# A change to a kernel

A Trainium2 kernel in raw Bass. Each change is traced through the code before it is run; then its result is given, and at the end why.

## The inputs

From the reference program:

~~~python
D_MODEL = 1024
BATCH = 1
SEQ = 1024
DEPTH = 2
D_MIX = D_MODEL
HEAD_DIM = 64
D_M = D_MIX // 4
M_HEADS = D_M // HEAD_DIM
M_CHUNK = 64
D_A = D_MIX // 4
A_HEADS = D_A // HEAD_DIM
IDX_HEADS = 4
IDX_DIM = 64
TOPK_MAX = 256
Q_BLOCK = 128
D_S = D_MIX // 2
S_HEADS = D_S // HEAD_DIM
S_GROUPS = 2
S_STATE = 128
S_CONV = 4
S_CHUNK = 64
CONV_DIM = D_S + 2 * S_GROUPS * S_STATE
ROPE_THETA = 500000.0
ROPE_DIM = HEAD_DIM // 4
D_FF = -(-8 * D_MODEL // (3 * 256)) * 256
EPS = 1e-6
N_IN = (4 * D_M + 2 * M_HEADS) + (3 * D_A + IDX_HEADS * IDX_DIM + IDX_DIM + IDX_HEADS) + (D_S + CONV_DIM + S_HEADS)
kernel_name = "hymba_style_mlstm_dsa_ssd_hybrid"
_drawn_inputs = setup_inputs
def setup_inputs(seed: int = 0) -> dict:
    key = jax.random.key(seed)
    ks = jax.random.split(key, 18)
    f32 = jnp.float32
    nrm = lambda k, shape, s: jax.random.normal(k, shape, f32) * s
    x = jax.random.normal(ks[0], (BATCH, SEQ, D_MODEL), f32)
    positions = jnp.broadcast_to(jnp.arange(SEQ, dtype=jnp.int32), (BATCH, SEQ))
    norm_w = 1.0 + nrm(ks[1], (DEPTH, 4, D_MODEL), 0.02)
    w_in = nrm(ks[2], (DEPTH, D_MODEL, N_IN), D_MODEL ** -0.5)
    i_bias = nrm(ks[3], (DEPTH, M_HEADS), 0.1)
    f_bias = jax.random.uniform(ks[4], (DEPTH, M_HEADS), f32, 3.0, 6.0)
    mlstm_gate_bias = jnp.concatenate([i_bias, f_bias], axis=-1)
    mlstm_norm_w = 1.0 + nrm(ks[5], (DEPTH, D_M), 0.02)
    conv_w = nrm(ks[6], (DEPTH, S_CONV, CONV_DIM), S_CONV ** -0.5)
    conv_b = nrm(ks[7], (DEPTH, CONV_DIM), 0.02)
    dt0 = jnp.exp(jax.random.uniform(ks[8], (DEPTH, S_HEADS), f32, math.log(1e-3), math.log(1e-1)))
    dt_bias = dt0 + jnp.log(-jnp.expm1(-dt0))
    a_log = jnp.log(jax.random.uniform(ks[9], (DEPTH, S_HEADS), f32, 1.0, 16.0))
    d_skip = 1.0 + nrm(ks[10], (DEPTH, S_HEADS), 0.1)
    ssd_norm_w = 1.0 + nrm(ks[11], (DEPTH, D_S), 0.02)
    w_out = nrm(ks[12], (DEPTH, D_MIX, D_MODEL), D_MIX ** -0.5)
    w_gate = nrm(ks[13], (DEPTH, D_MODEL, D_FF), D_MODEL ** -0.5)
    w_up = nrm(ks[14], (DEPTH, D_MODEL, D_FF), D_MODEL ** -0.5)
    w_down = nrm(ks[15], (DEPTH, D_FF, D_MODEL), D_FF ** -0.5)
    return {"x": x, "positions": positions, "norm_w": norm_w, "w_in": w_in,
            "mlstm_gate_bias": mlstm_gate_bias, "mlstm_norm_w": mlstm_norm_w,
            "conv_w": conv_w, "conv_b": conv_b, "dt_bias": dt_bias, "a_log": a_log,
            "d_skip": d_skip, "ssd_norm_w": ssd_norm_w, "w_out": w_out,
            "w_gate": w_gate, "w_up": w_up, "w_down": w_down}
def setup_inputs(seed=0):
    import zlib
    import numpy as np
    out = dict(_drawn_inputs(seed))
    spreads = {}
    factors = {}
    for name, (base, spread) in spreads.items():
        noise = np.random.default_rng([zlib.crc32(name.encode()), seed]).standard_normal(out[name].shape)
        drawn = base * np.exp(spread * noise) if base else spread * noise
        out[name] = __import__('jax').numpy.asarray(drawn.astype(out[name].dtype))
    for name, factor in factors.items():
        out[name] = (out[name] * factor).astype(out[name].dtype)
    return out
~~~

## The kernel

This version passes the check below. Parts that the changes do not touch are left out, as marked.

~~~python
from contextlib import ExitStack
import numpy as np
import concourse.bass as bass
from concourse import mybir
F32 = mybir.dt.float32
F32R = mybir.dt.float32r
F16 = mybir.dt.float16
U8 = mybir.dt.uint8
I32 = mybir.dt.int32
ACT = mybir.ActivationFunctionType
ALU = mybir.AluOpType
AX = mybir.AxisListType
P = 128
D = 1024
S = 1024
DEPTH = 2
KT = D // P
NT = S // P
PLACES = 3
assert (NT - 2) % PLACES == 0
HALF = 512
HD = 64
MH = 4
AH = 4
SH = 8
SG = 2
DFF = 2816
FB = DFF // 256
# ... lines 29 to 35 stand in the diff
C_AQ, C_AK, C_AV = 1032, 1288, 1544
C_IQ, C_IK, C_IW = 1800, 2056, 2120
# ... lines 38 to 40 left out
U_XBC, U_SZ, U_MO, U_MQ, U_MK, U_MV = 10, 18, 22, 24, 26, 28
N_PROJ = 30
UNIT_COL = {}
for _u0, _c0, _n in ((U_IQ, C_IQ, 2), (U_AK, C_AK, 2), (U_AV, C_AV, 2), (U_AQ, C_AQ, 2), (U_XBC, C_XBC, 8),
                     (U_SZ, C_SZ, 4), (U_MQ, C_MQ, 2), (U_MK, C_MK, 2), (U_MV, C_MV, 2), (U_MO, C_MO, 2)):
# ... lines 46 to 56 left out
        self.sem, self.per_layer = sem, per_layer
# ... lines 58 to 81 left out
def build(nc, x, positions, norm_w, w_in, gate_b, m_norm_w, conv_w, conv_b, dt_bias, a_log, d_skip, s_norm_w,
# ... lines 83 to 87 left out
    with ctx:
        def sb(name, shape, dt=F32, stack=ctx):
            return stack.enter_context(nc.sbuf_tensor(name, shape, dt))
# ... lines 91 to 95 left out
        ps = ctx.enter_context(nc.psum_tensor("ps", [P, 8, HALF], F32))
# ... lines 97 to 111 left out
        width = [(c + 1) * P for c in range(NT)]
# ... lines 113 to 115 left out
        gcol = mb("gcol", [P, NT, 4, MH])
        scol = mb("scol", [P, NT, 4, SH])
        iwc = mb("iwc", [P, NT, AH])
        decm = mb("decm", [P, 2, NT])
        decs = mb("decs", [P, SH, NT])
# ... lines 121 to 125 left out
        ak = ab("ak", [P, 2, S])
        aq = ab("aq", [P, 2, S])
# ... lines 128 to 135 left out
        tap = [ab(f"tap{k}", [P, S]) for k in range(4)]
        kth = ab("kth", [P, NT - 2])
# ... lines 138 to 197 left out
        pj = sig("pj", 4 * FB)
        half_pj = sig("half_pj", 2 * N_PROJ)
# ... lines 200 to 207 stand in the diff
        aux_free = [sig(f"aux_free{s}", (n_aux + 1 - s) // 2) for s in range(2)]
        bias_step = sig("bias_step", 1)
# ... lines 210 to 213 left out
        rope_p = sig("rope_p", 3 * 4)
        acc = sig("acc", NT * AH)
        masked = sig("masked", NT)
        selected = sig("selected", NT - 2)
        taps = sig("taps", 4 * 8)
        conv = sig("conv", 3 * 8)
# ... lines 220 to 238 left out
        with nc.Block() as block:
            @block.sync
            def _(sp):
                sp.dma_start(cst[:, :], table).then_inc(const_in.sem, 16)
                sp.dma_start(smr[:, :].bitcast(I32), positions.broadcast_to([P, S])).then_inc(const_in.sem, 16)
# ... lines 244 to 251 left out
            def _(v):
                ang, turns, half = tap[0], tap[1], tap[2]
                v.wait_ge(const_in.sem, 32)
                v.tensor_copy(ang[:, :], smr[:, :].bitcast(I32)).then_inc(rot_step.sem, 1)
# ... lines 256 to 258 left out
                v.tensor_scalar(turns[:, :], ang[:, :], float(1 / (2 * np.pi)), 12582912.0, ALU.mult, ALU.add).then_inc(rot_step.sem, 1)
                v.wait_ge(rot_step.sem, 3)
                v.tensor_scalar(turns[:, :], turns[:, :], 12582912.0, None, ALU.subtract).then_inc(rot_step.sem, 1)
                for i, part in enumerate(TWO_PI_PARTS):
                    v.wait_ge(rot_step.sem, 4 + i)
                    v.scalar_tensor_tensor(out=ang[:, :], in0=turns[:, :], scalar=-part, in1=ang[:, :],
                                           op0=ALU.mult, op1=ALU.add).then_inc(rot_step.sem, 1)
# ... lines 266 to 268 left out
                v.tensor_scalar(cosf[:, :], half[:, :], -2.0, 1.0, ALU.mult, ALU.add).then_inc(rot_step.sem, 1)
            @block.scalar
            def _(act):
                act.wait_ge(rot_step.sem, 8)
                act.activation(sinf[:, :], tap[0][:, :], ACT.Sin).then_inc(rot_act.sem, 1)
                act.activation(tap[2][:, :], tap[0][:, :], ACT.Sin, scale=0.5).then_inc(rot_act.sem, 1)
                act.wait_ge(rot_act.sem, 2)
                act.activation(tap[2][:, :], tap[2][:, :], ACT.Square).then_inc(rot_act.sem, 1)
        for L in range(DEPTH):
# ... lines 278 to 284 left out
            lg, pt, oatt = [iq[:, 0], iq[:, 1]], [ik[:, :], smw[:, :, :].rearrange("p k n -> p (k n)")], [cosf[:, 0:AH * HD], cosf[:, AH * HD:2 * AH * HD]]
            mx, nb, sm_, rs = 32, 36, 40, 48
            N_PAIRS = NT * AH
            cols_full = sig("cols_full", 3)
            cols_out = sig("cols_out", 3)
            pair01 = ps[:, 0:2, :].rearrange("p a b -> p (a b)")
            pair23 = ps[:, 2:4, :].rearrange("p a b -> p (a b)")
            c_clear = sig("c_clear", 4)
            c_qk = sig("c_qk", N_PAIRS)
            c_max = sig("c_max", N_PAIRS)
            c_bias = sig("c_bias", N_PAIRS)
            c_exp = sig("c_exp", N_PAIRS)
            c_turn = sig("c_turn", N_PAIRS)
            c_pt = sig("c_pt", N_PAIRS)
            c_pv = sig("c_pv", N_PAIRS)
            c_out = sig("c_out", 2 * NT)
            c_cat = sig("c_cat", NT)
# ... lines 302 to 307 stand in the diff
                def _(sp):
                    def x_tile(t):
                        if t >= 2:
                            sp.wait_ge(*aux_full[aux(("norm", t - 2))[0]](L, aux(("norm", t - 2))[1] + 1))
                        sp.dma_start(tap[t % 2][:, :], out[t * P:(t + 1) * P, :]).then_inc(xa_in[t % 2].sem, 16)
                    def unit(u):
                        if u >= 3:
                            sp.wait_ge(*w_lo(L, u - 1))
                        dst = tiles(raw[u % 2][:, :])
                        if u == U_IK:
                            for j in range(2):
                                sp.dma_start(dst[:, :, HD * j:HD * (j + 1)], row(L, w_in_v)[0, :, :, C_IK:C_IK + HD])\
                                  .then_inc(raw_in[u % 2].sem, 16)
                        else:
                            c0 = UNIT_COL[u]
                            sp.dma_start(dst, row(L, w_in_v)[0, :, :, c0:c0 + P]).then_inc(raw_in[u % 2].sem, 16)
# ... lines 324 to 349 left out
                def _(pool):
# ... lines 351 to 359 left out
                    def rotate(i):
                        u, dst = rope_tiles[i]
                        n = 3 * (i - 3)
                        pool.wait_ge(*evicted(u))
                        pool.tensor_tensor(dst, stage[u % 2][:, 3:], cosf[:, :], ALU.mult).then_inc(rope_p.sem, 1)
                        pool.wait_ge(*copied(("rope", i)))
                        pool.tensor_tensor(tap[3][:, :], tap[3][:, :], sinf[:, :], ALU.mult).then_inc(rope_p.sem, 1)
# ... lines 367 to 374 stand in the diff
                    lo(0)
                    lo(1)
                    for u in range(N_PROJ):
                        if u + 2 < N_PROJ:
# ... lines 379 to 383 left out
                    for c in range(KEPT):
# ... lines 385 to 388 left out
                def _(act):
                    def hi(u):
# ... lines 391 to 398 left out
                        act.activation(whi[u % 2][:, :], src, ACT.Copy).then_inc(w_hi.sem, 1)
                    def stat(t):
# ... lines 401 to 404 left out
                        act.activation(tap[2][:, :], tap[t % 2][:, :], ACT.Square, accum_out=small[:, s:s + 1]).then_inc(a_stat.sem, 1)
# ... lines 406 to 409 left out
                    def norm_hi(t):
                        s, n, bank = aux(("norm", t))
                        act.wait_ge(*aux_full[s](L, n + 1))
                        act.activation(act_hi[:, :, t * P:(t + 1) * P], tiles(bank), ACT.Copy).then_inc(a_hi.sem, 1)
                    def evac(u, half):
                        cols = slice(half * HALF, (half + 1) * HALF)
                        if u == U_SM:
                            act.wait_ge(*par_in(L, 16 * 13))
                            act.wait_ge(*projected(u, half))
                            act.activation(smr[:, cols], ps[:, half, :], ACT.Identity, bias=bcol[:, 0:1]).then_inc(half_ev.sem, 1)
                            return
                        v = u - 2
                        if half == 0:
                            if v in rope_of:
                                i = rope_of[v]
                                act.wait_ge(*(rope_v(L, 3 * i + 3) if i < 3 else rope_p(L, 3 * (i - 3) + 3)))
# ... lines 426 to 441 left out
                    def rope_copy(i):
                        s, n, bank = aux(("rope", i))
                        act.wait_ge(*aux_full[s](L, n + 1))
                        if i >= 1:
                            act.wait_ge(*(rope_v(L, 3 * i) if i <= 3 else rope_p(L, 3 * (i - 3))))
                        act.activation(tap[3][:, :], bank, ACT.Copy).then_inc(aux_free[s].sem, 1)
                    def columns(name, dst, src):
                        s, n, bank = aux(name)
                        act.wait_ge(*aux_full[s](L, n + 1))
                        act.activation(dst, src(bank), ACT.Copy).then_inc(aux_free[s].sem, 1)
# ... lines 452 to 454 left out
                    def conv_silu(u):
                        act.wait_ge(*conv(L, 3 * (u - U_XBC) + 3))
                        act.activation(stage[u % 2][:, 3:], tap[0][:, :], ACT.Silu).then_inc(csilu.sem, 1)
                        act.wait_ge(*csilu(L, u - U_XBC + 1))
                        spill_unit(u)
                    def conv_taps(u):
                        act.wait_ge(*evicted(u))
                        if u == U_XBC:
                            act.wait_ge(*copied("cw"))
                            act.wait_ge(*rope_p(L, 12))
                            act.wait_ge(*acc(L, NT * AH))
                        for k in range(4):
                            act.activation(tap[k][:, :], stage[u % 2][:, k:k + S], ACT.Identity,
                                           bias=convc[:, u - U_XBC, 4:5] if k == 3 else 0.0,
                                           scale=convc[:, u - U_XBC, k:k + 1]).then_inc(taps.sem, 1)
# ... lines 470 to 480 left out
                    def whole(u):
                        evac(u, 0)
                        evac(u, 1)
                        if u + 2 < N_PROJ:
                            hi(u + 2)
                    def relu(m):
                        s, n, bank = aux(("idx", m))
                        w = width[m // AH]
                        act.wait_ge(*aux_full[s](L, n + 1))
                        if m >= 2:
# ... lines 491 to 497 stand in the diff
                            rope_copy(rope_of[v])
                        if v in (U_AV, U_AV + 1):
                            columns(("av", v - U_AV), avr[:, :, P * (v - U_AV):P * (v - U_AV + 1)], tiles)
                    def exps(m):
                        c, h = divmod(m, AH)
# ... lines 503 to 505 left out
                        act.activation(lg[m % 2][:, 0:width[c]], lg[m % 2][:, 0:width[c]], ACT.Exp,
                                       bias=small[:, nb + m % 2:nb + m % 2 + 1], scale=HD ** -0.5,
                                       accum_out=small[:, sm_ + AH * (c % 2) + h:sm_ + AH * (c % 2) + h + 1]).then_inc(c_exp.sem, 1)
                    def turned_out(m):
# ... lines 510 to 512 left out
                        act.activation(pt[m % 2][:, 0:width[m // AH]],
                                       ps[:, 4:6, :].rearrange("p a b -> p (a b)")[:, 0:width[m // AH]],
                                       ACT.Copy).then_inc(c_pt.sem, 1)
                    def hi_rows(c):
                        act.wait_ge(*c_cat(L, c + 1))
                        dst = kept(c) if c < KEPT else act_hi[:, 2:4, c * P:(c + 1) * P]
                        act.activation(dst, tiles(ps[:, 6 + c % 2, 256:512]), ACT.Copy).then_inc(c_hi.sem, 1)
                    def kept_hi(c):
# ... lines 521 to 526 stand in the diff
                            turned_out(k - 2)
                        if k < N_PAIRS:
# ... lines 529 to 536 stand in the diff
                        if k == 11:
                            act.wait_ge(*rows_v(L, 2))
                            act.activation(t2, t1, ACT.Ln).then_inc(rows_a.sem, 1)
                        if k == 15:
                            act.wait_ge(*rows_v(L, 16))
                            act.activation(t1[32:36], t1[32:36], ACT.Exp).then_inc(rows_a.sem, 1)
                            act.activation(t1[64:68], t1[64:68], ACT.Exp).then_inc(rows_a.sem, 1)
                            act.activation(t1[96:100], t1[96:100], ACT.Exp, scale=-1.0).then_inc(rows_a.sem, 1)
                            act.activation(dec_row, dec_row, ACT.Exp).then_inc(rows_a.sem, 1)
                        if k == 17:
                            act.wait_ge(*rows_v(L, 22))
# ... lines 548 to 566 stand in the diff
                    whole(2)
                    rope_copy(0)
                    whole(3)
                    rope_copy(1)
                    evac(4, 0)
# ... lines 572 to 578 stand in the diff
                        relus(q + 1)
                        relus(q + 2)
                        evac(u, 1)
# ... lines 582 to 588 stand in the diff
                            conv_silu(u - 1)
                        if U_XBC <= u < U_XBC + 8:
                            conv_taps(u)
                        if u >= U_SZ:
# ... lines 593 to 599 stand in the diff
                        attend(k + 2)
                        evac(u, 1)
                        if u + 2 < N_PROJ:
                            hi(u + 2)
# ... lines 604 to 611 stand in the diff
                        act.sem_inc(act_fin.sem, 1)
                @block.tensor
                def _(pe):
                    def quarter(u, q):
                        half, s = q // 2, u % 2
                        if q == 0:
                            pe.wait_ge(*w_lo(L, u + 1))
                        if q % 2 == 0 and u >= 1:
                            pe.wait_ge(*evicted(u - 1, half))
                        wh, wl = tiles(whi[s][:, :]), tiles(wlo[s][:, :])
                        cols = slice(half * HALF, (half + 1) * HALF)
                        for k in range(4 * (q % 2), 4 * (q % 2) + 4):
                            for m, (w, a) in enumerate(((wh, act_hi), (wh, act_lo), (wl, act_hi))):
                                mm = pe.matmul(ps[:, half, :], w[:, k], a[:, k, cols],
                                               start=(k == 0 and m == 0), stop=(k == KT - 1 and m == 2))
                        if q % 2 == 1:
                            mm.then_inc(half_pj.sem, 1)
# ... lines 629 to 667 left out
                    def index(m):
                        c, h = divmod(m, AH)
                        s, bank = take(("idx", m))
                        q0 = HD * (h % 2)
                        for b0 in range(0, width[c], HALF):
                            b1 = min(b0 + HALF, width[c])
                            mm = pe.matmul(bank[:, b0:b1], iq[q0:q0 + HD, h // 2, c * P:(c + 1) * P],
# ... lines 675 to 681 stand in the diff
                            swap_halves(rope_of[v])
                        if v in (U_AV, U_AV + 1):
                            pe.wait_ge(*evicted(v))
                            turn(("av", v - U_AV), stage[v % 2][:, 3:])
                    def logits(m):
                        c, h = divmod(m, AH)
                        q = slice(HD * (h % 2), HD * (h % 2) + HD)
# ... lines 689 to 699 stand in the diff
                        c = m // AH
                        pe.wait_ge(*c_exp(L, m + 1))
                        if m >= 1:
                            pe.wait_ge(*c_pt(L, m))
                        for j in range(c + 1):
                            mm = pe.transpose(ps[:, 4 + j // 4, (j % 4) * P:(j % 4 + 1) * P], lg[m % 2][:, j * P:(j + 1) * P], ident)
                        mm.then_inc(c_turn.sem, 1)
                    def values(m):
                        c, h = divmod(m, AH)
# ... lines 709 to 711 left out
                        if h == 0 and c >= 2 + KEPT:
                            pe.wait_ge(*c_lo(L, c - 1 - KEPT))
# ... lines 714 to 717 left out
                    def cat_turn(c):
                        pe.wait_ge(*c_out(L, 2 * c + 2))
                        for i in range(2):
                            mm = pe.transpose(ps[:, 6 + c % 2, 256 + i * P:256 + (i + 1) * P], oatt[c % 2][:, i * P:(i + 1) * P], ident)
                        mm.then_inc(c_cat.sem, 1)
                    def row_columns(src):
                        for j in range(NT):
                            mm = pe.transpose(tiles(pair01)[:, j], src[:, j * P:(j + 1) * P], ident)
                        mm.then_inc(cols_full.sem, 1)
                    def attend(k):
                        if k >= 3:
                            values(k - 3)
                        if 2 <= k < N_PAIRS + 2:
                            turn_weights(k - 2)
                        if k < N_PAIRS:
# ... lines 733 to 747 stand in the diff
                                          start=True, stop=True)
                            for h in range(SH):
                                mm = pe.matmul(pair01[:, 16 + 8 * h:24 + 8 * h], cst[0:SH, K_SEL + P * h:K_SEL + P * (h + 1)], al_row,
                                               start=True, stop=True)
                            mm.then_inc(cols_full.sem, 1)
                    quarter(4, 0)
                    quarter(4, 1)
                    swap_halves(2)
# ... lines 756 to 774 stand in the diff
                def _(v):
                    v.wait_ge(*par_in(L, 16 * 13))
                    def normalise(t):
                        v.wait_ge(*a_stat(L, 3 * t + 3))
                        v.scalar_tensor_tensor(out=tap[t % 2][:, :], in0=tap[t % 2][:, :],
# ... lines 780 to 792 left out
                    for i in range(3):
                        u, dst = rope_tiles[i]
                        v.wait_ge(*evicted(u))
                        v.tensor_tensor(dst, stage[u % 2][:, 3:], cosf[:, :], ALU.mult).then_inc(rope_v.sem, 1)
                        v.wait_ge(*copied(("rope", i)))
                        v.tensor_tensor(tap[3][:, :], tap[3][:, :], sinf[:, :], ALU.mult).then_inc(rope_v.sem, 1)
                        v.wait_ge(*rope_v(L, 3 * i + 2))
                        v.tensor_tensor(dst, dst, tap[3][:, :], ALU.add).then_inc(rope_v.sem, 1)
                    v.wait_ge(*copied("iw"))
                    for m in range(NT * AH):
                        c, h = divmod(m, AH)
                        sc = score[:, sbase[c]:sbase[c] + width[c]]
                        v.wait_ge(*copied(("idx", m)))
# ... lines 806 to 808 left out
                        else:
                            v.wait_ge(*acc(L, m))
                            v.scalar_tensor_tensor(out=sc, in0=src, scalar=iwc[:, c, h:h + 1], in1=sc,
                                                   op0=ALU.mult, op1=ALU.add).then_inc(acc.sem, 1)
                    for c in range(NT):
                        diag = score[:, sbase[c] + c * P:sbase[c] + width[c]]
                        v.wait_ge(*acc(L, (c + 1) * AH))
                        v.tensor_tensor(diag, diag, cst[:, K_NEG:K_NEG + P], ALU.add).then_inc(masked.sem, 1)
                    v.wait_ge(*masked(L, NT))
                    for c in range(2):
                        n = score[:, sbase[c]:sbase[c] + width[c]]
# ... lines 820 to 823 left out
                    def maximum(m):
                        c, h = divmod(m, AH)
                        if h == 0 and c >= 2:
                            v.wait_ge(*selected(L, c - 1))
                        v.wait_ge(*c_qk(L, m + 1))
# ... lines 829 to 835 stand in the diff
                        v.tensor_scalar(small[:, nb + m % 2:nb + m % 2 + 1], small[:, mx + m % 2:mx + m % 2 + 1],
                                        -(HD ** -0.5), None, ALU.mult).then_inc(c_bias.sem, 1)
                    def rows_out(c):
                        v.wait_ge(*c_pv(L, AH * (c + 1)))
                        if c >= 2:
                            v.wait_ge(*c_cat(L, c - 1))
                        v.reciprocal(small[:, rs:rs + AH], small[:, sm_ + AH * (c % 2):sm_ + AH * (c % 2) + AH]).then_inc(c_out.sem, 1)
                        v.wait_ge(*c_out(L, 2 * c + 1))
                        v.tensor_tensor(heads(oatt[c % 2], HD), heads(ps[:, 6 + c % 2, 0:256], HD),
                                        small[:, rs:rs + AH].rearrange("p (h e) -> p h e", e=1).broadcast_to([P, AH, HD]),
                                        ALU.mult).then_inc(c_out.sem, 1)
                    def lo_rows(c):
                        v.wait_ge(*c_hi(L, c + 1))
                        v.tensor_tensor(act_lo[:, 2:4, c * P:(c + 1) * P], ps[:, 6 + c % 2, 256:512].rearrange("p (k n) -> p k n", n=P),
# ... lines 850 to 897 left out
                    def attend(m):
                        maximum(m)
                        if m % AH == 3 and m >= 7:
                            rows_out((m - 7) // AH)
                        if m % AH == 2 and m >= 10 + AH * KEPT:
                            lo_rows((m - 10) // AH)
                        if m == 8:
                            v.wait_ge(*csilu(L, 8))
                            then(v.scalar_tensor_tensor(out=t0, in0=smr[:, :], scalar=-1.0, in1=smr[:, :], op0=ALU.mult, op1=ALU.max))
                        if m == 10:
                            v.wait_ge(*rows_a(L, 1))
                            gates_log()
                        if m == 12:
                            gates_m()
                        if m == 14:
                            gates_m_rows()
                        if m == 16:
                            gates_s()
                        if m == 18:
                            gates_s_rows()
                    v.memset(small[:, 60:61], 0.0)
                    blocks = range(2, NT)
                    of = lambda c: score[:, sbase[c]:sbase[c] + width[c]]
# ... lines 921 to 940 stand in the diff
                            v.scalar_tensor_tensor(out=bits, in0=bits, scalar=1 << (b - 1), in1=short,
                                                   op0=ALU.bitwise_xor, op1=ALU.bitwise_xor)
# ... lines 943 to 952 stand in the diff
                        v.drain()
                        v.tensor_tensor_scan(nth, eq, eq, 0.0, ALU.add, ALU.max)
                        v.drain()
                        v.scalar_tensor_tensor(out=eq, in0=nth, scalar=at(held, c), in1=eq, op0=ALU.is_le, op1=ALU.mult)
                        v.drain()
# ... lines 958 to 964 stand in the diff
                            attend(c * AH + h)
# ... lines 966 to 1014 left out
            with nc.Block() as block:
# ... lines 1016 to 1032 left out
                def _(pool):
# ... lines 1034 to 1038 left out
                    def step(c, s, n):
# ... lines 1040 to 1050 left out
                        pool.tensor_tensor(wk[:, :, :], heads(mk, HD), of(gcol, 2, MH, HD), ALU.mult).then_inc(weighted.sem, 1)
# ... lines 1052 to 1054 left out
                        pool.tensor_tensor(xdt[:, :, :], xr, of(scol, 3, SH, HD), ALU.mult).then_inc(weighted.sem, 1)
# ... lines 1056 to 1061 left out
                        pool.tensor_tensor(xw[:, :, :], xr, of(scol, 2, SH, HD), ALU.mult).then_inc(weighted.sem, 1)
# ... lines 1063 to 1170 left out
                def _(act):
                    act.preload_act_table_set("natural_log_exp_and_others")
                    def rows(c, s):
                        for b, (dst, src) in enumerate((
# ... lines 1175 to 1179 left out
                            act.activation(dst, src, ACT.Copy).then_inc(rowed.sem, 1)
# ... lines 1181 to 1185 left out
                    def hi(c):
                        now = slice(c * P, (c + 1) * P) if isinstance(c, int) else bass.ds(c * P, P)
                        act.wait_ge(*gated(L, c + 1))
                        act.activation(act_hi[:, 0:2, now], catf[:, :, :], ACT.Copy).then_inc(cat_hi.sem, 1)
                        act.wait_ge(*cat_ps(L, 2 * c + 2))
                        act.activation(act_hi[:, 4:8, now], tiles(bank(4)), ACT.Copy).then_inc(cat_hi.sem, 1)
# ... lines 1192 to 1207 left out
                def _(v):
# ... lines 1209 to 1235 left out
                    def step(c, s, n):
# ... lines 1237 to 1264 left out
                        for p in range(2):
                            for e in range(2):
                                q = slice(HD * e, HD * e + HD)
                                v.scalar_tensor_tensor(
# ... lines 1269 to 1271 left out
                                    op0=ALU.mult, op1=ALU.add).then_inc(m_state.sem, 1)
# ... lines 1273 to 1292 left out
                        v.tensor_tensor(smem[:, :, :], smem[:, :, :],
                                        decs[:, :, at].broadcast_to([P, SH, HD]), ALU.mult).then_inc(s_state.sem, 1)
                        v.wait_ge(*s_state(L, 2 * c + 1))
                        v.tensor_tensor(smem[:, :, :], smem[:, :, :], heads(bank(7), HD), ALU.add).then_inc(s_state.sem, 1)
# ... lines 1297 to 1301 left out
                        for g in range(SG):
                            yg = y[:, 4 * g:4 * g + 4].rearrange("p a b -> p (a b)")
                            v.tensor_tensor_reduce(catr[:, 256 * (1 + g):256 * (2 + g)], yg, yg, 1.0, 0.0,
                                                   ALU.mult, ALU.add, small[:, S_SS + g:S_SS + g + 1]).then_inc(s_v.sem, 1)
# ... lines 1306 to 1339 left out
            with nc.Block() as block:
# ... lines 1341 to 1408 left out
                def _(act):
                    act.preload_act_table_set("natural_log_exp_and_others")
                    for k in range(KT):
                        act.wait_ge(*wo_ready(k))
                        act.activation(wohi[:, k], wo_place[k][:, :], ACT.Copy).then_inc(w_hi.sem, 1)
                    for s in range(2):
                        act.wait_ge(*raw_in[s](L, ff_in(U_FF + s, s)))
                        act.activation(whi[s][:, :], raw[s][:, :], ACT.Copy).then_inc(w_hi.sem, 1)
                    def hi(t):
                        act.wait_ge(*d_turn(L, t + 1))
                        act.activation(act_hi[:, :, t * P:(t + 1) * P], tiles(turn_bank(t)), ACT.Copy).then_inc(d_hi.sem, 1)
# ... lines 1420 to 1430 left out
                def _(v):
# ... lines 1432 to 1440 left out
                    for t in range(NT):
# ... lines 1442 to 1447 left out
                        v.tensor_tensor(xres[s][:, :], xres[s][:, :], mixn[s][:, :], ALU.add).then_inc(d_x.sem, 1)
# ... lines 1449 to 1468 left out
            with nc.Block() as block:
                @block.sync
                def _(sp):
                    def load(u, s, src, tiled):
                        sp.wait_ge(*w_lo(L, u - 1))
                        dst = tiles(raw[s][:, :]) if tiled else raw[s][:, :]
                        sp.dma_start(dst, src).then_inc(raw_in[s].sem, 16)
# ... lines 1476 to 1503 left out
                def _(pool):
# ... lines 1505 to 1531 left out
                    for t in range(NT):
                        pool.wait_ge(*e_yn(L, t + 1))
                        pool.wait_ge(*e_in[t % 2](L, 16 * (NT // 2)))
                        pool.tensor_tensor(resid[t], resid[t], yacc[:, t], ALU.add).then_inc(e_x.sem, 1)
                @block.scalar
                def _(act):
                    def ring_hi(u, s, hi_t):
                        act.wait_ge(*raw_in[s](L, ff_in(u, s)))
                        act.activation(hi_t[s][:, :], raw[s][:, :], ACT.Copy).then_inc(w_hi.sem, 1)
# ... lines 1541 to 1545 left out
                    def hid_hi(b, j, p):
                        act.wait_ge(*hidden(L, 2 * b + j + 1))
                        act.activation(hhi[p][:, j], hf[:, :], ACT.Copy).then_inc(h_hi.sem, 1)
# ... lines 1549 to 1615 left out
                def _(v):
# ... lines 1617 to 1622 left out
                    def add_tile(b, t):
# ... lines 1624 to 1626 left out
                        v.tensor_tensor(yacc[:, t], yacc[:, t], turn_bank(t), ALU.add).then_inc(y_add.sem, 1)
                    def add(b):
# ... lines 1629 to 1661 left out
~~~

## The check

Each version is built for the chip and then run in the instruction-level simulator with its race detector on. The run must end, and the outputs must be finite and agree with the reference within bounds. A version can fail by a data race, a semaphore race, a deadlock, NaN or inf, wrong values, a read of memory that it has not written, or a refusal by the build. The simulator fills memory that was never written with NaN and refuses most reads of bytes that still belong to an earlier tile.

## Change 1, to the kernel above

~~~diff
--- before.py
+++ after.py
@@ -29,7 +29,9 @@
 TOPK = 256
 EPS = 1e-6
 NEG = -1e30
-KEPT = 4
+KEPT = 6
+EARLY = 8
+U_EARLY = 20
 TWO_PI_PARTS = (6.28125, 0.0019350051879882812, 3.0198e-07)
 C_MQ, C_MK, C_MV, C_MO = 0, 256, 512, 768
 C_MI, C_MF = 1024, 1028
@@ -200,8 +202,9 @@
         half_ev = sig("half_ev", 2 * N_PROJ)
         spilled = [sig(f"spilled{s}", 16 * 10) for s in range(2)]
         aux_names = ["cw"] + [("norm", t) for t in range(NT)] + ["iw", ("rope", 0), ("rope", 1), ("rope", 2)]
-        aux_names += [("idx", m) for m in range(12)] + [("rope", 3)] + [("idx", m) for m in range(12, 24)] + [("rope", 4)]
-        aux_names += [("idx", m) for m in range(24, NT * AH)] + [("av", 0), ("av", 1), ("rope", 5), ("rope", 6)]
+        for _m, _after in ((0, ("rope", 3)), (8, ("rope", 4)), (16, ("av", 0)), (24, ("av", 1))):
+            aux_names += [("idx", _m + _i) for _i in range(8)] + [_after]
+        aux_names += [("rope", 5), ("rope", 6)]
         aux_at = {name: i for i, name in enumerate(aux_names)}
         n_aux = len(aux_names)
         aux_full = [sig(f"aux_full{s}", (n_aux + 1 - s) // 2) for s in range(2)]
@@ -302,6 +305,7 @@
             c_hi = sig("c_hi", NT)
             c_lo = sig("c_lo", NT - KEPT)
             c_kept = sig("c_kept", KEPT)
+            dots = lambda m: pair23 if m >= 4 * AH else ps[:, 2 + m % 2, :]
             kept = lambda c: tiles(score[:, sbase[c]:sbase[c] + 2 * P] if c else sinf[:, HALF:HALF + 2 * P])
             with nc.Block() as block:
                 @block.sync
@@ -367,8 +371,9 @@
                         pool.wait_ge(*rope_p(L, n + 2))
                         pool.tensor_tensor(dst, dst, tap[3][:, :], ALU.add).then_inc(rope_p.sem, 1)
                     def conv_sum(j):
+                        pool.wait_ge(*taps(L, 4 * j + 2))
+                        pool.tensor_tensor(tap[0][:, :], tap[0][:, :], tap[1][:, :], ALU.add).then_inc(conv.sem, 1)
                         pool.wait_ge(*taps(L, 4 * j + 4))
-                        pool.tensor_tensor(tap[0][:, :], tap[0][:, :], tap[1][:, :], ALU.add).then_inc(conv.sem, 1)
                         pool.tensor_tensor(tap[2][:, :], tap[2][:, :], tap[3][:, :], ALU.add).then_inc(conv.sem, 1)
                         pool.wait_ge(*conv(L, 3 * j + 2))
                         pool.tensor_tensor(tap[0][:, :], tap[0][:, :], tap[2][:, :], ALU.add).then_inc(conv.sem, 1)
@@ -491,7 +496,7 @@
                             act.wait_ge(*acc(L, m - 1))
                         act.activation(tap[m % 2][:, 0:w], bank[:, 0:w], ACT.Relu).then_inc(aux_free[s].sem, 1)
                     def relus(q):
-                        for m in range(3 * q, min(3 * q + 3, NT * AH)):
+                        for m in range(2 * q, 2 * q + 2):
                             relu(m)
                     def extras(v):
                         if v in rope_of and v > U_IQ + 1:
@@ -521,6 +526,18 @@
                         act.wait_ge(*projected(N_PROJ - 1))
                         act.wait_ge(*c_hi(L, c + 1))
                         act.activation(act_hi[:, 2:4, c * P:(c + 1) * P], kept(c), ACT.Copy).then_inc(c_kept.sem, 1)
+                    def rows_columns_out(n):
+                        act.wait_ge(*cols_full(L, n))
+                        if n == 1:
+                            act.activation(gcol[:, :, :, :], pair01.rearrange("p (c q r) -> p c q r", q=4, r=32)[:, :, :, 0:MH], ACT.Copy)\
+                               .then_inc(cols_out.sem, 1)
+                        if n == 2:
+                            act.activation(scol[:, :, :, :], pair01.rearrange("p (c q r) -> p c q r", q=4, r=32)[:, :, :, 0:SH], ACT.Copy)\
+                               .then_inc(cols_out.sem, 1)
+                        if n == 3:
+                            act.activation(decm[:, :, :], pair01[:, 0:16].rearrange("p (k n) -> p k n", n=NT), ACT.Copy)
+                            act.activation(decs[:, :, :], pair01[:, 16:80].rearrange("p (k n) -> p k n", n=NT), ACT.Copy)\
+                               .then_inc(cols_out.sem, 1)
                     t0, t1, t2, t3 = rows_t
                     def attend(k):
                         if 2 <= k < N_PAIRS + 2:
@@ -529,8 +546,9 @@
                             exps(k)
                         if k % AH == 1 and k >= 9:
                             hi_rows((k - 9) // AH)
-                        if 24 <= k < 24 + KEPT:
-                            kept_hi(k - 24)
+                        if N_PAIRS <= k < N_PAIRS + KEPT // 2:
+                            kept_hi(2 * (k - N_PAIRS))
+                            kept_hi(2 * (k - N_PAIRS) + 1)
                         if k == 9:
                             act.wait_ge(*rows_v(L, 1))
                             act.activation(t0, t0, ACT.Exp, scale=-1.0).then_inc(rows_a.sem, 1)
@@ -548,19 +566,8 @@
                             act.activation(t3[0:SH], t3[0:SH], ACT.Exp).then_inc(rows_a.sem, 1)
                             act.activation(t2[32:40], arow[0:SH], ACT.Exp).then_inc(rows_a.sem, 1)
                             act.activation(al_row, arow[0:SH, P - 1::P], ACT.Exp).then_inc(rows_a.sem, 1)
-                        if k == 30:
-                            act.wait_ge(*cols_full(L, 1))
-                            act.activation(gcol[:, :, :, :], pair01.rearrange("p (c q r) -> p c q r", q=4, r=32)[:, :, :, 0:MH], ACT.Copy)\
-                               .then_inc(cols_out.sem, 1)
-                        if k == 32:
-                            act.wait_ge(*cols_full(L, 2))
-                            act.activation(scol[:, :, :, :], pair01.rearrange("p (c q r) -> p c q r", q=4, r=32)[:, :, :, 0:SH], ACT.Copy)\
-                               .then_inc(cols_out.sem, 1)
-                        if k == 34:
-                            act.wait_ge(*cols_full(L, 3))
-                            act.activation(decm[:, :, :], pair01[:, 0:16].rearrange("p (k n) -> p k n", n=NT), ACT.Copy)
-                            act.activation(decs[:, :, :], pair01[:, 16:80].rearrange("p (k n) -> p k n", n=NT), ACT.Copy)\
-                               .then_inc(cols_out.sem, 1)
+                        if k > N_PAIRS:
+                            rows_columns_out(k - N_PAIRS)
                     whole(0)
                     whole(1)
                     columns("iw", iwc[:, :, :], lambda b: tiles(b)[:, :, R_IW:R_IW + AH])
@@ -572,7 +579,7 @@
                     rope_copy(2)
                     evac(4, 1)
                     hi(6)
-                    for u in range(5, 8):
+                    for u in range(5, 9):
                         q = 4 * (u - 5)
                         relus(q)
                         evac(u, 0)
@@ -582,7 +589,10 @@
                         hi(u + 2)
                         relus(q + 3)
                         extras(u - 1)
-                    for u in range(8, U_MQ):
+                    for u in range(9, U_MQ):
+                        if u >= U_EARLY:
+                            attend(2 * (u - U_EARLY))
+                            attend(2 * (u - U_EARLY) + 1)
                         whole(u)
                         extras(u - 1)
                         if U_XBC <= u - 1 < U_XBC + 8:
@@ -593,7 +603,7 @@
                             act.wait_ge(*evicted(u))
                             spill_unit(u)
                     for u in range(U_MQ, N_PROJ):
-                        k = 4 * (u - U_MQ)
+                        k = EARLY + 4 * (u - U_MQ)
                         attend(k)
                         evac(u, 0)
                         attend(k + 1)
@@ -604,8 +614,9 @@
                         act.wait_ge(*evicted(u))
                         spill_unit(u)
                         attend(k + 3)
-                    for k in range(4 * (N_PROJ - U_MQ), N_PAIRS + 3):
+                    for k in range(EARLY + 4 * (N_PROJ - U_MQ), N_PAIRS + 3):
                         attend(k)
+                    rows_columns_out(3)
                     hi_rows(NT - 1)
                     for s in range(2):
                         act.wait_ge(*spilled[s](L, 160))
@@ -675,7 +686,7 @@
                                            ik[q0:q0 + HD, b0:b1], start=True, stop=True)
                         mm.then_inc(aux_full[s].sem, 1)
                     def indices(q):
-                        for m in range(3 * q, min(3 * q + 3, NT * AH)):
+                        for m in range(2 * q, 2 * q + 2):
                             index(m)
                     def extras(v):
                         if v in rope_of and v > U_IQ + 1:
@@ -689,11 +700,12 @@
                         if m == 0:
                             pe.wait_ge(*copied(aux_names[-1]))
                             pe.wait_ge(*copied(aux_names[-2]))
-                        else:
-                            pe.wait_ge(*c_max(L, m))
+                        elif m >= 2:
+                            pe.wait_ge(*c_max(L, m if c >= 4 else m - 1))
+                        dst = dots(m)
                         for b0 in range(0, width[c], HALF):
                             b1 = min(b0 + HALF, width[c])
-                            mm = pe.matmul(pair23[:, b0:b1], aq[q, h // 2, c * P:(c + 1) * P], ak[q, h // 2, b0:b1],
+                            mm = pe.matmul(dst[:, b0:b1], aq[q, h // 2, c * P:(c + 1) * P], ak[q, h // 2, b0:b1],
                                            start=True, stop=True)
                         mm.then_inc(c_qk.sem, 1)
                     def turn_weights(m):
@@ -733,15 +745,15 @@
                             logits(k)
                         if k % AH == 0 and k >= 8:
                             cat_turn((k - 8) // AH)
-                        if k == 29:
+                        if k == N_PAIRS:
                             pe.wait_ge(*rows_v(L, 24))
                             pe.wait_ge(*rows_a(L, 9))
                             pe.wait_ge(*evicted(N_PROJ - 1))
                             row_columns(rows_t[1])
-                        if k == 31:
+                        if k == N_PAIRS + 1:
                             pe.wait_ge(*cols_out(L, 1))
                             row_columns(rows_t[2])
-                        if k == 33:
+                        if k == N_PAIRS + 2:
                             pe.wait_ge(*cols_out(L, 2))
                             for p in range(2):
                                 pe.matmul(pair01[:, 8 * p:8 * p + 8], cst[0:MH, K_PAIR + P * p:K_PAIR + P * (p + 1)], dec_row,
@@ -756,19 +768,26 @@
                     quarter(4, 2)
                     quarter(4, 3)
                     pe.wait_ge(*rope_v(L, 9))
-                    for u in range(5, 8):
+                    for u in range(5, 9):
                         for q in range(4):
                             quarter(u, q)
                             indices(4 * (u - 5) + q)
                         extras(u - 1)
-                    for u in range(8, U_MQ):
+                    for u in range(9, U_EARLY):
                         project(u)
                         extras(u - 1)
+                    for u in range(U_EARLY, U_MQ):
+                        attend(2 * (u - U_EARLY))
+                        quarter(u, 0)
+                        attend(2 * (u - U_EARLY) + 1)
+                        quarter(u, 1)
+                        quarter(u, 2)
+                        quarter(u, 3)
                     for u in range(U_MQ, N_PROJ):
                         for q in range(4):
                             quarter(u, q)
-                            attend(4 * (u - U_MQ) + q)
-                    for k in range(4 * (N_PROJ - U_MQ), N_PAIRS + 3):
+                            attend(EARLY + 4 * (u - U_MQ) + q)
+                    for k in range(EARLY + 4 * (N_PROJ - U_MQ), N_PAIRS + 3):
                         attend(k)
                     cat_turn(NT - 1)
                 @block.vector
@@ -829,7 +848,7 @@
                         if m >= 2:
                             v.wait_ge(*c_turn(L, m - 1))
                         v.memset(small[:, 61:62], 0.0)
-                        v.tensor_tensor_reduce(lg[m % 2][:, 0:width[c]], pair23[:, 0:width[c]],
+                        v.tensor_tensor_reduce(lg[m % 2][:, 0:width[c]], dots(m)[:, 0:width[c]],
                                                score[:, sbase[c]:sbase[c] + width[c]], 1.0, -3.4e38, ALU.add, ALU.max,
                                                small[:, mx + m % 2:mx + m % 2 + 1]).then_inc(c_max.sem, 1)
                         v.wait_ge(*c_max(L, m + 1))
@@ -921,20 +940,26 @@
                     order = sinf[:, 0:HALF].bitcast(F16)
                     tie = lambda c: ties[:, sbase[c] - sbase[2]:sbase[c] - sbase[2] + width[c]]
                     at = lambda t, c: t[:, c - 2:c - 1]
-                    bits, short = kth[:, :].bitcast(I32), ps[:, 7, 0:NT - 2].bitcast(I32)
+                    bits = kth[:, :].bitcast(I32)
+                    spare = lambda n: ps[:, 7 if n <= FIRST else 5, 0:NT - 2].bitcast(I32)
                     def count(op):
                         for c in blocks:
                             v.tensor_scalar(tie(c), of(c), at(kth, c), 0.0, op, ALU.add, accum_out=at(held, c))
                         v.drain()
+                    FIRST = 32 - EARLY + 1
                     v.memset(kth[:, :], 0.0)
                     v.drain()
                     count(ALU.is_ge)
+                    short = spare(0)
                     v.tensor_scalar(short, held[:, :], float(TOPK), -1.0, ALU.is_lt, ALU.mult)
                     v.drain()
                     v.tensor_scalar(bits, short, 1 << 30, None, ALU.bitwise_xor)
                     v.drain()
                     for b in range(30, -1, -1):
+                        if 31 - b == FIRST:
+                            v.wait_ge(*rope_p(L, 12))
                         count(ALU.is_ge)
+                        short = spare(31 - b)
                         v.tensor_scalar(short, held[:, :], float(TOPK), float(1 << b), ALU.is_lt, ALU.mult)
                         v.drain()
                         if b:
@@ -943,10 +968,11 @@
                         else:
                             v.tensor_tensor(bits, bits, short, ALU.bitwise_xor)
                         v.drain()
+                        if 31 - b >= FIRST:
+                            attend(31 - b - FIRST)
                     count(ALU.is_gt)
                     v.tensor_scalar(held[:, :], held[:, :], -1.0, float(TOPK), ALU.mult, ALU.add)
                     v.drain()
-                    v.wait_ge(*rope_p(L, 12))
                     def choose(c):
                         sc, eq, nth = of(c), tie(c), order[:, 0:width[c]]
                         v.tensor_scalar(eq, sc, at(kth, c), None, ALU.is_equal)
@@ -958,7 +984,9 @@
                         v.scalar_tensor_tensor(out=sc, in0=sc, scalar=at(kth, c), in1=eq, op0=ALU.is_gt, op1=ALU.add)
                         v.drain()
                         v.tensor_scalar(sc, sc, 1.0, -NEG, ALU.subtract, ALU.mult).then_inc(selected.sem, 1)
-                    for c in range(NT):
+                    attend(EARLY - 1)
+                    choose(2)
+                    for c in range(2, NT):
                         if c + 1 in blocks:
                             choose(c + 1)
                         for h in range(AH):
~~~

### Trace

1. Hunks in order.
 - Constants: `KEPT` 4→6, new `EARLY = 8`, `U_EARLY = 20`.
 - `aux_names` is reordered: groups of 8 idx, each followed by rope 3, rope 4, av 0 or av 1, then rope 5 and 6.
 - New `dots(m)`: bank 2+m%2 for m<16, else `pair23`.
 - `conv_sum` starts its first add at `taps` 4j+2.
 - `relus`/`indices` take two per quarter, over units 5 to 8.
 - `rows_columns_out` replaces the copies at k 30/32/34; `kept_hi` moves to k = 32..34.
 - ACT and PE run attends 0..7 in units 20..23, then 8..31 in units 24..29.
 - `logits` waits are relaxed; `row_columns` moves to k 32/33, and the matmuls on `dec_row` and `al_row` to k 34.
 - Vector: `spare` picks bank 7 or 5, attends 0..6 go inside the bisection, the `rope_p` wait moves up, and `attend(EARLY - 1)` and `choose(2)` precede the loop.

2. Aux order. Does the order of takes match the names? PE u=5 takes idx 0..7, then `extras(4)` = rope 3; u=6 idx 8..15, rope 4; u=7 idx 16..23, av 0; u=8 idx 24..31, av 1; u=9 and u=10 give rope 5 and 6. The names agree, and ACT's `relus(q)`..`relus(q + 3)` with `extras(u - 1)` follow the same order. The count stays 1+8+1+3+32+6 = 51. PE drops `extras` for u≥20, where v≥19 matches neither the rope units nor the av units.

3. `conv_sum`. Does the early add read tap 0 and 1 before they are written? ACT increments `taps` once per tap in order, and the ACT queue is strict FIFO, so 4j+2 means taps 0 and 1. Pool writes tap 0 while ACT writes taps 2 and 3, which are different tensors. The next unit's taps follow `conv_silu(u-1)`, which waits `conv(L, 3 * (u - U_XBC) + 3)`; the third add waits 3j+2, so both partial sums are in. Nothing is left open here.

4. `logits` and the two banks. m=0 waits for both last aux copies (both slots). m=1 writes bank 3, covered by the same wait. m=2 waits `c_max` 1, so maximum(0) has left bank 2; m=3 waits 2. For m=15 (c=3) the width is 512, exactly one bank. m=16 writes banks 2 and 3 and waits `c_max` 16, so maxima 0..15 are finished. m=31 waits 31. PE is at most one ahead, always on the other bank, so there is no collision.

5. Are `aq`/`ak` rotated before PE reads them at u=20? `logits` itself does not wait on `rope_p`. ACT's `evac(11, 0)` has v=9, rope index 6, and waits `rope_p` 12; PE's quarter for unit 12 waits `evicted(11)`. Unit 20 comes later. Closed by the `rope_p(L, 3 * (i - 3) + 3)` wait. `lg` (iq) and `pt` (ik, smw) are written only after `c_qk`, hence after all index matmuls.

6. Bisection scratch. FIRST = 32-8+1 = 25. Passes n=1..25 use bank 7; attend(0) follows n=25; n=26..31 use bank 5; attends 1..6 follow those. Can an aux read of bank 5 still be live at n=26? attend(0) waited `c_qk` 1, which PE raised after `copied` of the last two aux names. Does the attention touch bank 5 then? `turn_weights(m)` writes bank 4+j//4 with j≤c; m≤7 gives c≤1, so bank 4. `turned_out` reads the first 256 columns, bank 4. Bank 5 is first written at m=16, after vector's attend(16).
 Bank 7 is first written by `values(4)`, which needs `c_pt` 5, hence vector's attend(4), after n=29. Vector is done with bank 7 at n=25. The writes are int32, 4 bytes, and each instruction has at most one PSUM tensor input. Each use is followed by `v.drain()`.

7. Vector order. Attends 0..6 follow n=25..31, then attend(7), `choose(2)`. maximum(8) waits `selected` 1, supplied by `choose(2)`. In the loop c=2 runs `choose(3)`, then 8..11; c=7 has no further choose. attend(7) runs `rows_out(0)`, which writes cosf; `choose` uses sinf. Both follow the `rope_p` 12 wait now at n=25. `kth` and `held` were already live across attends before. Where `held` lies is in left-out lines.

8. Deadlock, unit 20. PE: logits(0), quarter(20,0), logits(1), quarters 1..3. ACT: exps(0), exps(1), then `whole(20)`. quarter(20,0) needs `evicted(19,0)` and lo of unit 20, both from work before ACT's attend(0). Vector attends 0 and 1 need only `c_qk` 1 and 2. Unit 21: turn(0) needs `c_exp` 1 from ACT attend(0); turned_out(0) needs turn(0); maximum(2) needs turn(0); PE attend(3) needs `c_pt` 1 from ACT attend(2), and quarter(21,0) needs eviction 20 from `whole(20)` before it. Unit 24: PE `cat_turn(0)` needs rows_out(0), fed by values(3) at PE k=6. Vector m=8 waits `csilu` 8, finished by ACT at u=18. No cycle.

9. Tail. 8+24 = 32, then k=32..34. PE 32 writes banks 0/1 after `evicted(N_PROJ - 1)`. ACT 33 copies n=1 after turned_out(31), and PE's turn(31) precedes its own `cols_out` 1 wait at 33. PE 34 runs values(31) before waiting `cols_out` 2, given by ACT 34; n=3 follows the loop. `hi_rows(6)` at k=33 needs `cat_turn(6)`, at PE 32 before `row_columns`. No cycle, and each rewrite of banks 0/1 waits for the previous copy.

10. KEPT = 6. `kept(4)` and `kept(5)` use 256 columns of score blocks 4 and 5, whose last reader is maximum(19) or (23), before `c_cat`. `kept_hi` at 32, 33, 34 covers 0..5; `hi_rows(5)` is at k=29. `hi_rows(6)` writes `act_hi` at k=33, after `kept_hi(0)` waited `projected(N_PROJ - 1)`. `lo_rows` in the loop needs m≥34, so never runs; with KEPT=4 it ran 4 and 5, leaving 6 and 7 of four counts to the left-out tail, matching the new total of 2.
 The `c_lo` wait in `values` now never fires. Does values(24) overwrite bank 6 under `hi_rows(4)`? It depends on `c_pt` 25, given at ACT k=26, after `hi_rows(4)` at k=25. The `c_pt` wait line is left out, yet pt is the operand of values; vector's `lo_rows` no longer reads the bank for c=4.

11. Weighing. No step ended in a fault. The riskiest new access is the scratch in bank 5 during n=26..31, closed by PE's two `copied` waits at m=0 reaching vector through `c_qk`. Remaining risk sits in left-out aliases (`held`, `rows_t`, pool's kept loop). The forecast is a pass.

Verdict before the run: it passes the check (chance of passing: 83 in 100).

### Result

The version passed the check. It also gave the right result on a Trainium2 chip.

## Why change 1 passed

A near version failed with a data race:

~~~text
PsumBankConflict: PSUM bank conflict (core 0): DVE WRITE(ps) and the earlier PE WRITE(ps) both use PSUM bank 5, partitions 0-31, and nothing orders them: the earlier instruction is PE instruction #636 and engine DVE is only synchronized with PE instructions through #578.
Prior Instruction I-1833 :  PE Matmult out=[dt.float32@ps_set+2560:[[4096, 128], [1, 512]]] in=[dt.float32@stage0_set+515:[[1027, 128], [1, 512]], dt.float32@cst_set+384:[[2817, 128], [1, 128]]] start_tensor_calc=True stop_tensor_calc=True tile_size=(128, 128) tile_position=(0, 0)  update:S[aux_full1]++1
[cut]
~~~

From that version to this one:

~~~diff
--- before.py
+++ after.py
@@ -941,5 +941,6 @@
                     tie = lambda c: ties[:, sbase[c] - sbase[2]:sbase[c] - sbase[2] + width[c]]
                     at = lambda t, c: t[:, c - 2:c - 1]
-                    bits, short = kth[:, :].bitcast(I32), ps[:, 5, 0:NT - 2].bitcast(I32)
+                    bits = kth[:, :].bitcast(I32)
+                    spare = lambda n: ps[:, 7 if n <= FIRST else 5, 0:NT - 2].bitcast(I32)
                     def count(op):
                         for c in blocks:
@@ -950,4 +951,5 @@
                     v.drain()
                     count(ALU.is_ge)
+                    short = spare(0)
                     v.tensor_scalar(short, held[:, :], float(TOPK), -1.0, ALU.is_lt, ALU.mult)
                     v.drain()
@@ -958,4 +960,5 @@
                             v.wait_ge(*rope_p(L, 12))
                         count(ALU.is_ge)
+                        short = spare(31 - b)
                         v.tensor_scalar(short, held[:, :], float(TOPK), float(1 << b), ALU.is_lt, ALU.mult)
                         v.drain()
~~~

The narrow place is the scratch `short`, which VectorE writes into PSUM while PE is running other work. The near version kept it in bank 5 for the whole bisection. Its message names a DVE write and a PE matmul in bank 5 that nothing orders. That matmul reads `stage0` and updates `aux_full1`, so it is an aux product and likely the `swap_halves` of rope 5: by the printed `aux_names`, rope 5 falls in slot 1 and its unit is even.

`spare` keeps passes n = 0 to 25 in bank 7. Those passes finish before VectorE's `attend(0)`. The earliest attention writes to bank 7 are for c = 1, from m = 4, and the weights of m = 4 depend on VectorE's attend(4), after n = 29.

From n = 26 the scratch is in bank 5. By then `attend(0)` has run `v.wait_ge(*c_qk(L, m + 1))`, and PE raises `c_qk` only after waiting `copied(aux_names[-1])` and `copied(aux_names[-2])`. Every aux product is therefore copied out. PE's next write to bank 5 is `turn_weights(16)`, where j = 4 first occurs, after the bisection. Bank 7 could not serve to the end, because c = 1 may reach it during n = 31 (not run).

The rule is in the message and in the PSUM skill page: two engines must be ordered per bank × quadrant.

The trace in hindsight. Step 6 decided it: it placed the switch from bank 7 to bank 5 between n = 25 and n = 26 and closed it with the two `copied` waits reaching VectorE through `c_qk`. It asked only about bank 5 from n = 26 and did not ask why bank 5 would fail earlier; the near version's run answers that. Steps 6 and 10 rely on the wait of `values` on `c_pt`, which is among left-out lines, and step 10 says so. Steps 7 and 11 left open where `held`, `rows_t` and pool's loop over the kept blocks lie; the simulator's pass settles these for its race detector, and the chip gave the right result.

To carry over. When scratch in PSUM is used while another engine's pipeline is moved to overlap it, list for each pass which bank the scratch occupies and name the wait that separates it from the other engine's last earlier and first later access to that bank, reads included.
